# A change to a kernel

A Trainium2 kernel in Tile. Each change is traced through the code before it is run; then its result is given, and at the end why.

## The inputs

From the reference program:

~~~python
D_MODEL = 1024
BATCH = 1
SEQ = 1024
DEPTH = 2
HEAD_DIM = 64
NSA_HEADS = 8
NSA_KV_HEADS = 2
CMP_LEN = 32
CMP_STRIDE = 16
SEL_LEN = 64
SEL_TOPK = 16
NSA_WINDOW = 512
SWA_HEADS = 8
SWA_KV_HEADS = 2
SWA_WINDOW = 128
Q_BLOCK = 128
MLSTM_HEADS = 4
MLSTM_QK_DIM = 128
MLSTM_V_DIM = 256
MLSTM_CHUNK = 64
CONV_WIDTH = 4
FFN_HIDDEN = -(-8 * D_MODEL // (3 * 256)) * 256
RMS_EPS = 1e-6
NEG_INF = -1e30
FORCE_SCORE = 1e9
NSA_REP = NSA_HEADS // NSA_KV_HEADS
SWA_REP = SWA_HEADS // SWA_KV_HEADS
AB_SPLITS = (NSA_HEADS * HEAD_DIM,) + (NSA_KV_HEADS * HEAD_DIM,) * 6 + (NSA_HEADS * 3, SWA_HEADS * HEAD_DIM, SWA_KV_HEADS * HEAD_DIM, SWA_KV_HEADS * HEAD_DIM)
AB_IN = sum(AB_SPLITS)
AB_MIX = (NSA_HEADS + SWA_HEADS) * HEAD_DIM
C_SPLITS = (2 * MLSTM_HEADS * MLSTM_QK_DIM, MLSTM_HEADS * MLSTM_V_DIM, MLSTM_HEADS * MLSTM_V_DIM, MLSTM_HEADS, MLSTM_HEADS)
C_IN = sum(C_SPLITS)
C_MIX = MLSTM_HEADS * MLSTM_V_DIM
kernel_name = 'nsa_swasink_mlstm_hybrid'
~~~

The reference program's inputs, by name, type and shape:

~~~text
x: float32 [1, 1024, 1024]
norm_mix: float32 [2, 1024]
norm_ffn: float32 [2, 1024]
ffn_w_gate: float32 [2, 1024, 2816]
ffn_w_up: float32 [2, 1024, 2816]
ffn_w_down: float32 [2, 2816, 1024]
ab_w_in: float32 [1, 1024, 2072]
ab_gate_bias: float32 [1, 24]
nsa_pos_k: float32 [1, 32, 64]
nsa_pos_v: float32 [1, 32, 64]
nsa_cmp_k_w1: float32 [1, 2048, 64]
nsa_cmp_k_w2: float32 [1, 64, 64]
nsa_cmp_v_w1: float32 [1, 2048, 64]
nsa_cmp_v_w2: float32 [1, 64, 64]
swa_sinks: float32 [1, 8]
ab_w_out: float32 [1, 1024, 1024]
c_w_in: float32 [1, 1024, 3080]
c_conv_w: float32 [1, 4, 1024]
c_conv_b: float32 [1, 1024]
c_igate_bias: float32 [1, 4]
c_fgate_bias: float32 [1, 4]
c_w_out: float32 [1, 1024, 1024]
final_norm: float32 [1024]
~~~

## The kernel

This version passes the check below. Parts that the changes do not touch are left out, as marked.

~~~python
import numpy as np
import concourse.bass as bass
# ... lines 3 to 8 stand in the diff
OP = mybir.AluOpType
AX = mybir.AxisListType
PSUM = bass.MemoryType.PSUM
D, T, P, H5 = 1024, 1024, 128, 512
NC = D // P
# ... lines 14 to 20 stand in the diff
        self.tc, self.nc, self.a, self.out = tc, tc.nc, a, out
    def page(self, tag, name, dt=F32, w=H5):
        n = PAGES[tag]
# ... lines 24 to 32 stand in the diff
        self.wp = ctx.enter_context(tc.tile_pool(name="wp", bufs=2))
        self.pg = ctx.enter_context(tc.tile_pool(name="pg", bufs=1))
        self.sm = ctx.enter_context(tc.tile_pool(name="sm", bufs=4))
        self.ps = ctx.enter_context(tc.tile_pool(name="ps", bufs=4, space=PSUM))
        self.dr = ctx.enter_context(tc.tile_pool(name="dr", bufs=1, space=bass.MemoryType.DRAM))
    def consts(self):
        nc, a = self.nc, self.a
        self.ident = self.cst.tile([P, P], F32, name="ident")
# ... lines 41 to 50 left out
        at = 0
# ... lines 52 to 66 left out
    def v(self, name, i):
        c = self.col[name] + i
        return self.vec[:, c:c + 1]
    def hi_copy(self, out, in_, eng="pool"):
        nc = self.nc
        if eng == "pool":
            nc.gpsimd.tensor_scalar(out, in_, 1.0, 0.0, op0=OP.mult, op1=OP.add)
        elif eng == "act":
            nc.scalar.copy(out, in_)
        else:
            nc.vector.tensor_copy(out, in_)
    def lo_sub(self, out, in_, hi):
        self.nc.vector.tensor_tensor(out, in_, hi.bitcast(F32), op=OP.subtract)
    def load_w(self, src, kc, width=256):
        nc = self.nc
        st = self.wp.tile([P, 8, 256], F32, name="ws", tag="ws")
        nc.sync.dma_start(st[:, :kc, :width], src.rearrange("(k p) n -> p k n", p=P))
        return [st[:, :kc, i:min(i + P, width)] for i in range(0, width, P)]
    def split_w(self, st):
        nc = self.nc
        kc, n = st.shape[1], st.shape[2]
        w = self.wp.tile([P, 2, 8, P], F32R, name="whl", tag="whl")
        self.w_i = getattr(self, "w_i", 0) + 1
        self.hi_copy(w[:, 0, :kc, :n], st, "act" if self.w_i % 2 else "pool")
        self.lo_sub(w[:, 1, :kc, :n], st, w[:, 0, :kc, :n])
        return w
    def product(self, ps, w, xs, start=True, stop=True):
        nc = self.nc
        n = len(xs)
        for k, (xh, xl) in enumerate(xs):
            nc.tensor.matmul(ps, w[:, 0, k], xh, start=(start and k == 0), stop=False)
            nc.tensor.matmul(ps, w[:, 0, k], xl, start=False, stop=False)
            nc.tensor.matmul(ps, w[:, 1, k], xh, start=False, stop=(stop and k == n - 1))
    def norm_begin(self):
        self.xs = [[None] * NC for _ in range(2)]
        self.sq = [None, None]
# ... lines 103 to 109 left out
        self.xs[hf][c] = (xh, xl)
        self.square(h, hf)
    def square(self, h, hf):
        nc = self.nc
        if self.sq[hf] is None:
            self.sq[hf] = self.cst.tile([P, H5], F32, name="sqa", tag=f"rb{hf}", bufs=1)
# ... lines 116 to 123 left out
        for hf in range(2):
# ... lines 125 to 136 left out
    def times_r(self, out, ps, hf, scale=1.0):
        nc = self.nc
        if scale == 1.0:
            nc.vector.tensor_tensor(out, ps, self.rb[hf], op=OP.mult)
        else:
            nc.vector.scalar_tensor_tensor(out, ps, scale, self.rb[hf], op0=OP.mult, op1=OP.mult)
    def begin(self):
        nc, a = self.nc, self.a
# ... lines 145 to 162 stand in the diff
                self.norm_chunk(h, hf, c, "nm", 0)
        self.norm_end()
    def attn_consts(self):
        nc, a = self.nc, self.a
        self.mk = self.at.tile([P, 5, P], F32R, name="mk")
        mk = self.mk.bitcast(F32)
# ... lines 169 to 179 stand in the diff
            nc.gpsimd.affine_select(self.mk8, self.mk8, [[-1, 4]], OP.not_equal, 1.0, base=-4 * k,
                                    channel_multiplier=1)
        self.pat = self.at.tile([P, 3], F32, name="pat")
        nc.vector.memset(self.pat, 1.0)
        nc.gpsimd.affine_select(self.pat, self.pat, [[-8, 3]], OP.is_ge, 0.0, base=-64, channel_multiplier=1)
        nc.gpsimd.affine_select(self.pat, self.pat, [[8, 3]], OP.is_ge, 0.0, base=71, channel_multiplier=-1)
        self.sink = self.at.tile([P, 8], F32, name="sink")
        s = a["swa_sinks"]
        nc.sync.dma_start(self.sink, bass.AP(tensor=s.tensor, offset=s.offset, ap=[[0, P], [1, 8]]))
        self.gbias = self.at.tile([24, 1], F32, name="gbias")
        nc.sync.dma_start(self.gbias, self.flat(a["ab_gate_bias"]).rearrange("(p o) -> p o", o=1))
        self.lg = self.at.tile([P, 8, 24], F32, name="lg")
    def build_k(self, kf, br, hf):
        nc = self.nc
        for g in range(2):
            ka = self.page("h" if br < 2 else "k", "ka", F32R)
            kb = self.page("h" if br < 2 else "k", "kb", F32R)
            s = slice(64 * g, 64 * g + 64)
            self.hi_copy(ka[0:64], kf[s], "pool")
            self.hi_copy(ka[64:128], kf[s], "act")
            self.lo_sub(kb[0:64], kf[s], ka[s])
            i = br + 1 if br < 2 else 0
            nc.scalar.copy(kb[64:88], self.pat[64:88, i:i + 1].to_broadcast([24, H5]))
            self.K[br, g, hf] = (ka, kb)
    def build_v(self, vf, br, hf):
        nc = self.nc
        p = self.tmp_ps()
        for j in range(4):
            nc.tensor.transpose(p[:, j * P:(j + 1) * P], vf[:, j * P:(j + 1) * P], self.ident)
        pv = p.rearrange("p (j g d) -> p j g d", j=4, g=2)
        for g in range(2):
            vt = self.page("k", "vt", F32R)
            vv = vt.rearrange("p (j h d) -> p j h d", j=4, h=2)
            nc.scalar.copy(vv[:, :, 0], pv[:, :, g])
            nc.vector.tensor_tensor(vv[:, :, 1], pv[:, :, g], vv[:, :, 0].bitcast(F32), op=OP.subtract)
            self.V[br, g, hf] = vt
    def ab_in(self):
# ... lines 217 to 223 stand in the diff
            def f(ps, hf):
                q = self.page("w", "qf")
                self.times_r(q, ps, hf, 0.125)
                qh = self.page("w", "qh", F32R)
                ql = self.page("w", "ql", F32R)
# ... lines 229 to 235 stand in the diff
                kf = self.page("w", "kf")
                self.times_r(kf, ps, hf)
                self.build_k(kf, br, hf)
            return f
        def v_tile(br):
            def f(ps, hf):
                vf = self.page("w", "vf")
                self.times_r(vf, ps, hf)
                self.build_v(vf, br, hf)
            return f
        def c_tile(kv):
            def f(ps, hf):
                for g in range(2):
                    if hf == 0:
                        self.kvs[kv, g] = self.page("k", "kvs")
                    s = slice(64 * g, 64 * g + 64)
                    for q in range(2):
                        nc.vector.tensor_tensor(self.kvs[kv, g][64 * q:64 * q + 64, hf * 256:(hf + 1) * 256],
                                                ps[s, q::2], self.rb[hf][s, q::2], op=OP.mult)
                if hf:
                    self.compress(kv)
            return f
        def g_tile(ps, hf):
            z = self.page("w", "gz")[0:24]
            self.nc.vector.tensor_tensor(z, ps[0:24], self.rb[hf][0:24], op=OP.mult)
            nc.vector.tensor_scalar(z, z, self.gbias, None, op0=OP.add)
            self.log_sigmoid(z, z)
            p = self.tmp_ps()
# ... lines 264 to 276 stand in the diff
                nc.sync.dma_start(st[:, :, :width], w_in[:, c0:c0 + width].rearrange("(k p) n -> p k n", p=P))
                ws = [st[:, :, :P]]
            else:
                ws = self.load_w(w_in[:, c0:c0 + width], NC)
            for w, f in zip(ws, fs):
                w = self.split_w(w)
                for hf in range(2):
# ... lines 284 to 289 stand in the diff
        t = self.page("w", "lst")[0:n]
        nc.vector.scalar_tensor_tensor(t, z, -1.0, z, op0=OP.mult, op1=OP.min)
        nc.scalar.activation(t, t, AF.Exp)
        nc.scalar.activation(t, t, AF.Ln, bias=1.0)
        nc.vector.scalar_tensor_tensor(out, z, 0.0, t, op0=OP.min, op1=OP.subtract)
    def compress(self, kv):
        nc, a = self.nc, self.a
        nb = 63
        w1 = self.wp.tile([P, 16, 64], F32, name="cw1", tag="ws")
# ... lines 299 to 305 stand in the diff
        post = self.at.tile([P, 16], F32, name="post", tag=f"post{kv}")
        nc.vector.tensor_copy(post, pp[:, :16])
        ps = self.tmp_ps()
        for i in range(16):
            nc.tensor.matmul(ps[:64, 128:129], w1[:, i], post[:, i:i + 1], start=(i == 0), stop=(i == 15))
        bias = self.at.tile([64, 1], F32, name="cbias", tag=f"cbias{kv}")
        nc.vector.tensor_copy(bias, ps[:64, 128:129])
        for g in range(2):
# ... lines 314 to 319 left out
            po = self.tmp_ps()
            if kv == 0:
                nc.tensor.matmul(po[:64, :nb], w2, s, start=True, stop=True)
                ka = self.at.tile([P, P], F32R, name=f"kac{g}")
                kb = self.at.tile([P, P], F32R, name=f"kbc{g}")
# ... lines 325 to 331 left out
            else:
                nc.tensor.matmul(po[:nb, :64], s, w2, start=True, stop=True)
                vt = self.at.tile([P, P], F32R, name=f"vtc{g}")
                nc.vector.memset(vt.bitcast(F32), 0.0)
                nc.scalar.copy(vt[:nb, 0:64], po[:nb, :64])
                nc.vector.tensor_tensor(vt[:nb, 64:128], po[:nb, :64], vt[:nb, 0:64].bitcast(F32), op=OP.subtract)
                self.Vc[g] = vt
# ... lines 339 to 345 stand in the diff
                nc.tensor.matmul(p[:, at:at + n], qa[:, r * P:(r + 1) * P], ka, start=True, stop=False,
                                 skip_group_check=True)
                nc.tensor.matmul(p[:, at:at + n], qb[0:88, r * P:(r + 1) * P], kb[0:88], start=False, stop=True,
                                 skip_group_check=True)
                at += n
            s = p[:, :at]
# ... lines 352 to 354 left out
            else:
                sv = s.rearrange("p (a b) -> p a b", a=mask.shape[1]) if len(mask.shape) == 3 else s
# ... lines 357 to 359 left out
    def key_parts(self, br, g, lo, hi):
        out = []
        while lo <= hi:
            hf = lo // 4
            e = min(hi, hf * 4 + 3)
            ka, kb = self.K[br, g, hf]
            s = slice((lo % 4) * P, (e % 4 + 1) * P)
# ... lines 367 to 388 stand in the diff
            for br in range(2):
                c = slice(4 + 4 * br, 8 + 4 * br)
                first = 0 if br == 0 else max(0, n - 4)
                if two:
                    w = (4 - first) * P
                    self.scores_stats(qa, qb, self.key_parts(br, g, first, 3), w,
                                      None if br == 0 else mk[:, 0:w], nm[:, 0, c], ls[:, 0, c])
                    w = (n - 3) * P
                    self.scores_stats(qa, qb, self.key_parts(br, g, 4, n), w,
                                      mk[:, 640 - w:640], nm[:, 1, c], ls[:, 1, c])
                else:
# ... lines 400 to 405 stand in the diff
                m = sm[:, 0]
                nc.vector.tensor_tensor(m, nm[:, 0], nm[:, 1], op=OP.min)
                d = sm[:, 2:4]
                nc.vector.tensor_tensor(d, m[:, None, :].to_broadcast([P, 2, 12]), nm, op=OP.subtract)
                nc.scalar.activation(d, d, AF.Exp)
                nc.vector.tensor_mul(d, d, ls)
# ... lines 412 to 421 left out
            nc.vector.tensor_tensor(cc.rearrange("p (b r) -> p b r", b=3), lc.rearrange("p (b r) -> p b r", b=3),
                                    gate, op=OP.add)
        else:
            nb = 4
            st = self.sm.tile([P, 2, 4], F32, name="stb")
            nm, ls = st[:, 0], st[:, 1]
            first = max(0, n - 1)
# ... lines 429 to 434 stand in the diff
            nc.vector.scalar_tensor_tensor(m, sink, -1.0, nm, op0=OP.mult, op1=OP.min)
            d = sm[:, 1:3]
            nc.vector.tensor_sub(d[:, 0], m, nm)
            nc.vector.tensor_add(d[:, 1], m, sink)
            nc.scalar.activation(d, d, AF.Exp)
# ... lines 440 to 449 left out
        nc.vector.tensor_tensor(cv[:, :, 1], ccv, cv[:, :, 0].bitcast(F32), op=OP.subtract)
        p = self.tmp_ps("cps")
        nc.tensor.transpose(p[:rows, :P], ct[:, :rows].bitcast(F32), self.ident)
# ... lines 453 to 461 stand in the diff
                    edge = br == 1 and j == n - 4
                    m = self.mk[:, 4] if j == n else self.mk[:, 0] if edge else None
                    ka, kb = self.K[br, g, j // 4]
                    s = slice((j % 4) * P, (j % 4 + 1) * P)
                    todo.append((ka[:, s], kb[:, s], self.V[br, g, j // 4][:, s], m))
        else:
            for j in range(max(0, n - 1), n + 1):
                ka, kb = self.K[2, g, j // 4]
# ... lines 470 to 472 left out
        po = self.acc("po")
        idb = self.identr[:, None, :].to_broadcast([P, 4, P])
        for i, (ka, kb, vt, m) in enumerate(todo):
            sp = self.tmp_ps("st")
            nc.tensor.matmul(sp, ka, qa, start=True, stop=False)
# ... lines 478 to 523 stand in the diff
            ws = self.load_w(w_out[:, c2 * 256:(c2 + 1) * 256], NC)
            for i, w in enumerate(ws):
                c = c2 * 2 + i
                w = self.split_w(w)
                for hf in range(2):
                    h = self.page("h", "h")
                    nc.sync.dma_start(h, self.spill[c][:, hf * H5:(hf + 1) * H5])
                    ps = self.acc()
                    self.product(ps, w, xs[hf])
                    nc.vector.tensor_add(h, h, ps)
                    self.h[hf][c] = h
                    self.norm_chunk(h, hf, c, "nf", layer)
        self.norm_end()
    def ffn(self, layer, last):
# ... lines 538 to 543 stand in the diff
            for m in range(c0, c1, 2):
                wgs = self.load_w(wg[:, m * P:(m + 2) * P], NC)
                wus = self.load_w(wu[:, m * P:(m + 2) * P], NC)
                for i in range(2):
                    wgi, wui = self.split_w(wgs[i]), self.split_w(wus[i])
                    for hf in range(2):
# ... lines 550 to 561 left out
                        self.hi_copy(hh, u, "pool")
                        self.lo_sub(hl, u, hh)
                        hid[m + i, hf] = (hh, hl)
# ... lines 565 to 592 stand in the diff
        st = self.wp.tile([P, 8, 256], F32, name="ws", tag="ws")
        nc.vector.memset(st[:, :, :P], 0.0)
        for j in range(2):
            nc.sync.dma_start(st[:, :, 32 * j:32 * j + 4],
                              w_in[:, 3072 + 4 * j:3076 + 4 * j].rearrange("(k p) n -> p k n", p=P))
        w = self.split_w(st[:, :, :P])
        bias = self.ml.tile([4, 2], F32, name="gb")
        nc.sync.dma_start(bias[:, 0:1], self.flat(a["c_igate_bias"]).rearrange("(p o) -> p o", o=1))
        nc.sync.dma_start(bias[:, 1:2], self.flat(a["c_fgate_bias"]).rearrange("(p o) -> p o", o=1))
# ... lines 602 to 608 stand in the diff
        for hf in range(2):
            nc.vector.memset(rt[hf], 0.0)
            ps = self.acc()
            self.product(ps, w, self.xs[hf])
# ... lines 613 to 618 left out
            M = self.M[hf]
# ... lines 620 to 642 left out
        self.tcol = self.ml.tile([P, 8, 4, 4], F32, name="tcol")
        for hf in range(2):
            p = self.tmp_ps()
            for j in range(4):
                nc.tensor.transpose(p[:, j * P:(j + 1) * P], rt[hf][:, j * P:(j + 1) * P], self.ident)
            for j in range(4):
                nc.vector.tensor_copy(self.tcol[:, hf * 4 + j],
                                      p[:, j * P:(j + 1) * P].rearrange("p (k h) -> p k h", k=4)[:, :, 0:4])
# ... lines 651 to 657 stand in the diff
        for h in range(4):
            nc.tensor.matmul(p[:, h * 8:h * 8 + 8], sel[:, h], dec, start=True, stop=True)
        self.dec = self.ml.tile([P, 4, 8], F32, name="decb")
        nc.vector.tensor_copy(self.dec.rearrange("p a b -> p (a b)"), p[:, :32])
        self.sel = sel
    def c_body(self):
# ... lines 664 to 675 stand in the diff
                raw = self.page("w", "raw", w=515)
# ... lines 677 to 683 left out
                nc.vector.tensor_scalar(y, raw[:, 0:512], self.v("cw", m), None, op0=OP.mult)
                for j in range(1, 4):
                    nc.vector.scalar_tensor_tensor(y, raw[:, j:j + 512], self.v("cw", j * 8 + m), y,
                                                   op0=OP.mult, op1=OP.add)
                nc.scalar.activation(y, y, AF.Silu, bias=self.v("cb", m))
# ... lines 689 to 703 stand in the diff
                vf = self.page("w", "vf")
                self.times_r(vf, ps, hf)
                p = self.tmp_ps()
                for j in range(4):
                    nc.tensor.transpose(p[:, j * P:(j + 1) * P], vf[:, j * P:(j + 1) * P], self.ident)
# ... lines 709 to 749 stand in the diff
        s = slice(j * P, (j + 1) * P)
        if n == 0:
            self.C = {}
        if n < 7:
            pk = self.tmp_ps()
            for h in range(4):
                nc.tensor.transpose(pk[:, h * P:(h + 1) * P], self.qk[4 + h, hf][:, s], self.ident)
            kw = self.page("w", "kw")
# ... lines 758 to 770 stand in the diff
                nc.scalar.activation(num, pi, AF.Copy, scale=self.tcol[:, n, 1, h:h + 1])
                nc.vector.tensor_add(num, num, pn)
            else:
# ... lines 774 to 785 stand in the diff
                                                   self.dec[:, h, n:n + 1], pc, op0=OP.mult, op1=OP.add)
# ... lines 787 to 834 stand in the diff
            self.setup(ctx)
            self.consts()
            self.begin()
            self.mixer_ab()
# ... lines 839 to 852 stand in the diff
        arrays[f"in_{name}"] = x
        args[name] = nc.dram_tensor(f"in_{name}", x.shape, mybir.dt.from_np(x.dtype), kind="ExternalInput").ap()
    out = nc.dram_tensor("out", (1, T, D), F32, kind="ExternalOutput").ap()
# ... lines 856 to 859 left out
~~~

## The check

Each version is built for the chip and then run in the instruction-level simulator with its race detector on. The run must end, and the outputs must be finite and agree with the reference within bounds. A version can fail by a data race, a semaphore race, a deadlock, NaN or inf, wrong values, a read of memory that it has not written, or a refusal by the build. The simulator fills memory that was never written with NaN and refuses most reads of bytes that still belong to an earlier tile. Tile gives a tile its slot at its first write; tiles of one tag take their slots in the order in which the code first writes them, while other ready work may be reordered; a deadlock over slots is found when the kernel is built. The race detector takes semaphore waits and drains, with what follows from them, as order. Queue order serves between TensorE's matmuls and transposes, except in the row-tile case below; on another engine it does not order a compute instruction's write after an earlier compute instruction's read, whatever the distance. It also counts as data races, when nothing orders them, two engines on one PSUM bank and 32-partition quadrant, reads included; two matmuls from different row tiles of one tiling mode into one bank and quadrant; and two Pool instructions in which different Q7 cores both read or both write the same 16 partitions, the cores being counted from each operand's start partition. A wait on an engine's compute instruction covers its earlier compute instructions. Most reads of SBUF or PSUM bytes last written under another tensor's name are refused, padding included.

## Change 1, to the kernel above

~~~diff
--- before.py
+++ after.py
@@ -3,6 +3,7 @@
 import concourse.tile as tile
 from concourse import mybir
 from concourse.masks import make_identity
+from itertools import chain
 F32 = mybir.dt.float32
 F32R = mybir.dt.float32r
 AF = mybir.ActivationFunctionType
@@ -14,7 +15,8 @@
 FFN = 2816
 NEG = -1e30
 EPS = 1e-6
-PAGES = {"x": 32, "h": 16, "k": 20, "w": 14}
+ORDER = (3, 2, 1, 0)
+PAGES = {"x": 32, "h": 16, "k": 20, "w": 10, "q": 8}
 PAGE = 516
 class Net:
     def __init__(self, tc, a, out):
@@ -24,9 +26,9 @@
         t = self.pg.tile([P, H5 if tag in "xh" else PAGE], dt, name=name, tag=tag, bufs=n)
         return t[:, :w]
     def acc(self, name="acc"):
-        return self.ps.tile([P, H5], F32, name=name, tag="acc")
+        return self.ps.tile([P, H5], F32, name=name, tag="acc", bufs=2)
     def tmp_ps(self, name="tp"):
-        return self.ps.tile([P, H5], F32, name=name, tag="tp")
+        return self.ps.tile([P, H5], F32, name=name, tag="tp", bufs=3)
     def setup(self, ctx):
         tc, nc = self.tc, self.nc
         self.cst = ctx.enter_context(tc.tile_pool(name="cst", bufs=1))
@@ -145,18 +147,17 @@
         self.spill = self.dr.tile([NC, P, T], F32, name="spill")
         self.norm_begin()
         x = a["x"].rearrange("b t d -> (b t) d")
+        xt = {}
         for hf in range(2):
-            xt = []
             for i in range(2):
-                st = self.wp.tile([P, 8, 256], F32, name="ws", tag="ws")
-                sv = st.rearrange("p a b -> p (a b)").rearrange("p (t d) -> p t d", t=2)
-                r = hf * H5 + i * 256
-                nc.sync.dma_start(sv, x[r:r + 256].rearrange("(t p) d -> p t d", p=P))
-                xt += [sv[:, 0], sv[:, 1]]
+                for j in range(4):
+                    t = xt[hf, i, j] = self.page("k", "xt")
+                    nc.sync.dma_start(t, x[hf * H5 + j * P:hf * H5 + (j + 1) * P, i * H5:(i + 1) * H5])
+        for hf in range(2):
             for c in range(NC):
                 p = self.tmp_ps()
                 for j in range(4):
-                    nc.tensor.transpose(p[:, j * P:(j + 1) * P], xt[j][:, c * P:(c + 1) * P], self.ident)
+                    nc.tensor.transpose(p[:, j * P:(j + 1) * P], xt[hf, c // 4, j][:, c % 4 * P:(c % 4 + 1) * P], self.ident)
                 h = self.page("h", "h0")
                 nc.scalar.copy(h, p)
                 nc.sync.dma_start(self.spill[c][:, hf * H5:(hf + 1) * H5], h)
@@ -169,11 +170,10 @@
         nc.vector.memset(mk, 0.0)
         nc.gpsimd.affine_select(self.mk[:, 0], mk[:, 0], [[1, P]], OP.is_gt, NEG, base=0, channel_multiplier=-1)
         nc.gpsimd.affine_select(self.mk[:, 4], mk[:, 4], [[-1, P]], OP.is_ge, NEG, base=0, channel_multiplier=1)
-        self.mkc = self.at.tile([P, 8, P], F32R, name="mkc")
+        self.mkc = self.at.tile([P, 184], F32R, name="mkc")
         mkc = self.mkc.bitcast(F32)
         nc.vector.memset(mkc, 0.0)
-        nc.gpsimd.affine_select(self.mkc, mkc, [[P, 8], [-16, P]], OP.is_ge, NEG, base=-31, channel_multiplier=1)
-        nc.gpsimd.affine_select(self.mkc, mkc, [[0, 8], [-1, P]], OP.is_ge, NEG, base=62, channel_multiplier=0)
+        nc.gpsimd.affine_select(self.mkc, mkc, [[-16, 184]], OP.is_ge, NEG, base=56 * 16 - 31, channel_multiplier=1)
         self.mk8 = self.at.tile([24, 4], F32, name="mk8")
         nc.vector.memset(self.mk8, 0.0)
         for k in range(6):
@@ -217,7 +217,7 @@
         nc, a = self.nc, self.a
         w_in = a["ab_w_in"][0]
         self.K, self.V = {}, {}
-        self.qs = self.dr.tile([2, 2, H5, T], F32, name="qs")
+        self.qs = self.dr.tile([2, 8, 2, 64, T], F32, name="qs")
         self.kvs = {}
         QA, KC, VC, KS, VS, KW, VW, G, QB, KB, VB = (0, 512, 640, 768, 896, 1024, 1152, 1280, 1304, 1816, 1944)
         def q_tile(kind, mt):
@@ -229,7 +229,7 @@
                 self.hi_copy(qh, q, "act")
                 self.lo_sub(ql, q, qh)
                 for i, t in enumerate((qh, ql)):
-                    nc.sync.dma_start(self.qs[kind, i, mt * P:(mt + 1) * P, hf * H5:(hf + 1) * H5], t.bitcast(F32))
+                    nc.sync.dma_start(self.qs[kind, 2 * mt:2 * mt + 2, i, :, hf * H5:(hf + 1) * H5], t.bitcast(F32))
             return f
         def k_tile(br):
             def f(ps, hf):
@@ -264,13 +264,7 @@
             for j in range(4):
                 nc.tensor.transpose(p[:, j * 24:j * 24 + 24], z[:, j * P:(j + 1) * P], self.ident[:24, :24])
             nc.vector.tensor_copy(self.lg[:, hf * 4:hf * 4 + 4].rearrange("p a b -> p (a b)"), p[:, :96])
-        plan = [(KC, 256, [c_tile(0), c_tile(1)]),
-                (QB, 256, [q_tile(1, 0), q_tile(1, 1)]), (QB + 256, 256, [q_tile(1, 2), q_tile(1, 3)]),
-                (KB, 256, [k_tile(2), v_tile(2)]),
-                (G, 24, [g_tile]),
-                (QA, 256, [q_tile(0, 0), q_tile(0, 1)]), (QA + 256, 256, [q_tile(0, 2), q_tile(0, 3)]),
-                (KS, 256, [k_tile(0), v_tile(0)]), (KW, 256, [k_tile(1), v_tile(1)])]
-        for c0, width, fs in plan:
+        def part(c0, width, fs):
             if width < P:
                 st = self.wp.tile([P, 8, 256], F32, name="ws", tag="ws")
                 nc.vector.memset(st[:, :, :P], 0.0)
@@ -284,6 +278,12 @@
                     ps = self.acc()
                     self.product(ps, w, self.xs[hf])
                     f(ps, hf)
+                yield
+        first = [(KC, 256, [c_tile(0), c_tile(1)]), (KS, 256, [k_tile(0), v_tile(0)]),
+                 (KW, 256, [k_tile(1), v_tile(1)]), (G, 24, [g_tile]), (QA, 256, [q_tile(0, 0), q_tile(0, 1)])]
+        second = [(QA + 256, 256, [q_tile(0, 2), q_tile(0, 3)]), (QB, 256, [q_tile(1, 0), q_tile(1, 1)]),
+                  (QB + 256, 256, [q_tile(1, 2), q_tile(1, 3)]), (KB, 256, [k_tile(2), v_tile(2)])]
+        return [chain(*[part(*x) for x in xs]) for xs in (first, second)]
     def log_sigmoid(self, out, z):
         nc = self.nc
         n, w = z.shape[0], z.free_size() if hasattr(z, "free_size") else z.shape[1]
@@ -299,7 +299,7 @@
         nc.sync.dma_start(w1, a["nsa_cmp_k_w1" if kv == 0 else "nsa_cmp_v_w1"][0].rearrange("(i q) e -> q i e", q=P))
         w2 = self.at.tile([64, 64], F32, name="cw2", tag=f"cw2{kv}")
         nc.sync.dma_start(w2, a["nsa_cmp_k_w2" if kv == 0 else "nsa_cmp_v_w2"][0])
-        pos = self.at.tile([16, P], F32, name="pos", tag=f"pos{kv}")
+        pos = self.page("w", "pos")[0:16, 0:P]
         nc.sync.dma_start(pos, a["nsa_pos_k" if kv == 0 else "nsa_pos_v"][0].rearrange("(i q) d -> i (q d)", q=2))
         pp = self.tmp_ps()
         nc.tensor.transpose(pp[:, :16], pos, self.ident[:16, :16])
@@ -339,7 +339,7 @@
     def scores_stats(self, qa, qb, parts, width, mask, nm, ls):
         nc = self.nc
         for r in range(4):
-            p = self.tmp_ps("sps")
+            p = self.ps.tile([P, H5], F32, name="sps", tag="ts", bufs=3)
             at = 0
             for ka, kb in parts:
                 n = ka.shape[1]
@@ -367,22 +367,24 @@
             out.append((ka[:, s], kb[:, s]))
             lo = e + 1
         return out
-    def block(self, kind, g, n):
+    def block(self, kind, g, n, big):
         nc = self.nc
         hf, nn = divmod(n, 4)
-        qa = self.page("x", "qa", F32R)
-        qb = self.page("x", "qb", F32R)
-        for i, dst in enumerate((qa[0:64], qa[64:128], qb[0:64])):
-            src = self.qs[kind, i % 2, g * 256:(g + 1) * 256, n * P:(n + 1) * P]
-            nc.sync.dma_start(dst.bitcast(F32).rearrange("d (r q) -> d r q", r=4), src.rearrange("(r d) q -> d r q", d=64))
+        qa = self.page("q", "qa", F32R)
+        qb = self.page("q", "qb", F32R)
+        src = self.qs[kind, 4 * g:4 * g + 4, :, :, n * P:(n + 1) * P]
+        nc.sync.dma_start(qa.bitcast(F32).rearrange("p (r q) -> p r q", r=4), src.rearrange("r i d q -> (i d) r q"))
+        nc.sync.dma_start(qb[0:64].bitcast(F32).rearrange("p (r q) -> p r q", r=4),
+                          src[:, 0].rearrange("r d q -> d r q"))
         nc.gpsimd.memset(qb[64:128].bitcast(F32), 0.0)
+        yield
         mk = self.mk.bitcast(F32).rearrange("p a b -> p (a b)")
         if kind == 0:
             st = self.sm.tile([P, 2, 2, 12], F32, name="st")
             nm, ls = st[:, 0], st[:, 1]
             two = n >= 4
             self.scores_stats(qa, qb, [(self.Kc[g][0][:, :64], self.Kc[g][1][:, :64])], 64,
-                              self.mkc.bitcast(F32)[:, n, :64], nm[:, 0, 0:4], ls[:, 0, 0:4])
+                              self.mkc.bitcast(F32)[:, 56 - 8 * n:120 - 8 * n], nm[:, 0, 0:4], ls[:, 0, 0:4])
             if two:
                 nc.vector.memset(nm[:, 1, 0:4], 1e20)
                 nc.vector.memset(ls[:, 1, 0:4], 0.0)
@@ -400,6 +402,7 @@
                     w = (n + 1) * P
                     self.scores_stats(qa, qb, self.key_parts(br, g, 0, n), w,
                                       mk[:, 640 - w:640], nm[:, 0, c], ls[:, 0, c])
+            yield
             nb = 12
             sm = self.sm.tile([P, 4, 12], F32, name="stc")
             if two:
@@ -429,6 +432,7 @@
             w = (n - first + 1) * P
             m3 = self.mk.bitcast(F32)
             self.scores_stats(qa, qb, self.key_parts(2, g, first, n), w, m3[:, 0:5:4] if n else m3[:, 4], nm, ls)
+            yield
             sm = self.sm.tile([P, 4, 4], F32, name="stcb")
             sink = self.sink[:, g * 4:(g + 1) * 4]
             m = sm[:, 0]
@@ -453,9 +457,10 @@
         nc.vector.tensor_tensor(qb[64:64 + rows].rearrange("p (r q) -> p r q", r=4),
                                 p[:rows, None, :P].to_broadcast([rows, 4, P]), self.mk8[:rows, :, None].to_broadcast([rows, 4, P]),
                                 op=OP.mult)
+        yield
         todo = []
         if kind == 0:
-            todo.append((self.Kc[g][0], self.Kc[g][1], self.Vc[g], self.mkc[:, n]))
+            todo.append((self.Kc[g][0], self.Kc[g][1], self.Vc[g], self.mkc[:, 56 - 8 * n:184 - 8 * n]))
             for br in range(2):
                 first = 0 if br == 0 else max(0, n - 4)
                 for j in range(first, n + 1):
@@ -478,46 +483,58 @@
             nc.tensor.matmul(sp, kb[0:88], qb[0:88], start=False, stop=m is None)
             if m is not None:
                 nc.tensor.matmul(sp.rearrange("p (r q) -> p r q", r=4), m, idb, start=False, stop=True)
-            e = self.page("w", "e")
+            e = self.page(big, "e")
             nc.scalar.activation(e, sp, AF.Exp)
-            eh = self.page("w", "eh", F32R)
-            el = self.page("w", "el", F32R)
+            eh = self.page(big, "eh", F32R)
+            el = self.page(big, "el", F32R)
             self.hi_copy(eh, e, "pool")
             self.lo_sub(el, e, eh)
             nc.tensor.matmul(po, vt, eh, start=(i == 0), stop=False)
             nc.tensor.matmul(po, vt, el, start=False, stop=(i == len(todo) - 1))
         t = self.page("w", "ot")
         nc.scalar.copy(t[0:64], po[64:128])
-        for r in range(4):
-            c = kind * 4 + 2 * g + r // 2
-            if (c, hf) not in self.o:
-                self.o[c, hf] = self.page("x", "o")
-            half = slice(64 * (r % 2), 64 * (r % 2) + 64)
-            nc.vector.tensor_tensor(self.o[c, hf][half, nn * P:(nn + 1) * P], po[0:64, r * P:(r + 1) * P],
-                                    t[0:64, r * P:(r + 1) * P], op=OP.add)
+        nc.vector.tensor_tensor(t[0:64], po[0:64], t[0:64], op=OP.add)
+        o = self.page("w", "o", F32R)
+        nc.scalar.copy(o[0:64], t[0:64])
+        self.lo_sub(o[64:128], t[0:64], o[0:64])
+        h0 = kind * 8 + 4 * g
+        nc.sync.dma_start(self.os[h0:h0 + 4, :, :, n * P:(n + 1) * P].rearrange("r i d q -> (i d) r q"),
+                          o.bitcast(F32).rearrange("p (r q) -> p r q", r=4))
+    def blocks(self, todo):
+        live = [None] * 4
+        for b in list(todo) + [None] * 3:
+            live = [self.block(*b) if b else None] + live[:3]
+            for i in ORDER:
+                if live[i]:
+                    next(live[i], None)
+            yield
     def mixer_ab(self):
         nc, tc = self.nc, self.tc
         self.Kc, self.Vc, self.o = {}, {}, {}
         with tc.tile_pool(name="at", bufs=1) as self.at:
             self.attn_consts()
-            self.ab_in()
+            self.os = self.dr.tile([16, 2, 64, T], F32, name="os")
+            first, second = self.ab_in()
+            for _ in first:
+                pass
             with tc.issue_after(self.last_silu.ins):
                 nc.scalar.preload_act_table_set("natural_log_exp_and_others")
-            for kind in (1, 0):
-                for g in range(2):
-                    for n in range(8):
-                        self.block(kind, g, n)
-        self.mix_out(self.a["ab_w_out"][0], 0)
-    def mix_out(self, w_out, layer):
-        nc = self.nc
+            todo = [(0, 0, n, "k") for n in range(8)]
+            for n in range(8):
+                todo += [(0, 1, n, "x"), (1, 0, n, "x"), (1, 1, n, "x")]
+            for _ in self.blocks(todo):
+                next(second, None)
         xs = [[None] * NC for _ in range(2)]
-        for hf in range(2):
-            for c in range(NC):
-                oh = self.page("k" if hf == 0 or c < 2 else "x", "oh", F32R)
-                ol = self.page("k" if hf == 0 or c < 2 else "x", "ol", F32R)
-                self.hi_copy(oh, self.o[c, hf], "pool")
-                self.lo_sub(ol, self.o[c, hf], oh)
-                xs[hf][c] = (oh, ol)
+        for c in (0, 1, 4, 5, 6, 7, 2, 3):
+            for hf in range(2):
+                xs[hf][c] = []
+                for i in range(2):
+                    t = self.page("x" if c in (0, 1, 4) else "k", "oh", F32R)
+                    nc.sync.dma_start(t.bitcast(F32), self.os[2 * c:2 * c + 2, i, :, hf * H5:(hf + 1) * H5])
+                    xs[hf][c].append(t)
+        self.mix_out(self.a["ab_w_out"][0], 0, xs)
+    def mix_out(self, w_out, layer, xs):
+        nc = self.nc
         self.norm_begin()
         self.h = [[None] * NC for _ in range(2)]
         for c2 in range(4):
@@ -538,6 +555,7 @@
         nc, a = self.nc, self.a
         wg, wu, wd = (a[f"ffn_w_{n}"][layer] for n in ("gate", "up", "down"))
         xs = self.xs
+        self.hg = {}
         groups = [(i, min(i + 4, 22)) for i in range(0, 22, 4)]
         for c0, c1 in groups:
             hid = {}
@@ -565,28 +583,40 @@
             final = c1 == 22
             if final:
                 self.norm_begin()
-            for c2 in range(4):
-                ws = self.load_w(wd[c0 * P:c1 * P, c2 * 256:(c2 + 1) * 256], c1 - c0)
-                for i, w in enumerate(ws):
-                    c = c2 * 2 + i
-                    w = self.split_w(w)
-                    for hf in range(2):
-                        ps = self.acc()
-                        self.product(ps, w, [hid[k, hf] for k in range(c0, c1)])
-                        h = self.h[hf][c]
-                        nc.vector.tensor_add(h, h, ps)
-                        if final:
-                            if last:
+            for hfs in ((0,), (1,)) if final and last else ((0, 1),):
+                for c2 in range(4):
+                    ws = self.load_w(wd[c0 * P:c1 * P, c2 * 256:(c2 + 1) * 256], c1 - c0)
+                    for i, w in enumerate(ws):
+                        c = c2 * 2 + i
+                        w = self.split_w(w)
+                        for hf in hfs:
+                            ps = self.acc()
+                            self.product(ps, w, [hid[k, hf] for k in range(c0, c1)])
+                            h = self.h[hf][c]
+                            nc.vector.tensor_add(h, h, ps)
+                            if final and last:
                                 self.square(h, hf)
-                            else:
+                                t = self.hg[hf, c] = self.page("x", "hg")
+                                nc.gpsimd.tensor_scalar(t, h, self.v("fin", c), 0.0, op0=OP.mult, op1=OP.add)
+                            elif final:
                                 nc.sync.dma_start(self.spill[c][:, hf * H5:(hf + 1) * H5], h)
                                 self.norm_chunk(h, hf, c, "nm", layer + 1)
+                if len(hfs) == 1:
+                    self.finish(hfs[0])
         if not last:
             self.norm_end()
     def mixer_c(self):
         with self.tc.tile_pool(name="ml", bufs=1) as self.ml:
             self.c_body()
-        self.mix_out(self.a["c_w_out"][0], 1)
+        xs = [[None] * NC for _ in range(2)]
+        for hf in range(2):
+            for c in range(NC):
+                oh = self.page("k" if hf == 0 or c < 2 else "x", "oh", F32R)
+                ol = self.page("k" if hf == 0 or c < 2 else "x", "ol", F32R)
+                self.hi_copy(oh, self.o[c, hf], "pool")
+                self.lo_sub(ol, self.o[c, hf], oh)
+                xs[hf][c] = (oh, ol)
+        self.mix_out(self.a["c_w_out"][0], 1, xs)
     def c_gates(self):
         nc, a = self.nc, self.a
         w_in = a["c_w_in"][0]
@@ -602,7 +632,7 @@
         rt = [self.page("k", "rt") for _ in range(2)]
         row = lambda name: [self.page("w", name)[0:4] for _ in range(2)]
         zi, lf, bc, u = row("zi"), row("lf"), row("bc"), row("u")
-        self.M = [self.ml.tile([4, H5], F32, name=f"M{hf}") for hf in range(2)]
+        self.M = [self.page("q", f"M{hf}")[0:4] for hf in range(2)]
         mp = self.ml.tile([4, 8], F32, name="mp")
         mL = self.ml.tile([4, 8], F32, name="mL")
         nc.vector.memset(mp[:, 0:1], 0.0)
@@ -651,7 +681,7 @@
         dec = self.ml.tile([4, 8], F32, name="dec")
         nc.vector.tensor_sub(dec, mp, mL)
         nc.scalar.activation(dec, dec, AF.Exp)
-        sel = self.ml.tile([4, 4, P], F32, name="sel")
+        sel = self.page("q", "sel")[0:4].rearrange("p (a b) -> p a b", a=4)
         nc.vector.memset(sel, 0.0)
         nc.gpsimd.affine_select(sel, sel, [[-1, 4], [0, P]], OP.not_equal, 1.0, base=0, channel_multiplier=1)
         p = self.tmp_ps()
@@ -664,12 +694,9 @@
         nc, a = self.nc, self.a
         w_in = a["c_w_in"][0]
         self.c_gates()
-        self.qk = {}
-        for m in range(8):
-            if m % 2 == 0:
-                ws = self.load_w(w_in[:, m * P:(m + 2) * P], NC)
+        self.qk, self.va, self.o = {}, {}, {}
+        def qk_tile(w, m):
             raws = []
-            w = self.split_w(ws[m % 2])
             for hf in range(2):
                 ps = self.acc()
                 self.product(ps, w, self.xs[hf])
@@ -689,15 +716,11 @@
                 if m >= 4:
                     nc.gpsimd.tensor_scalar(y, y, 128.0 ** -0.5, 0.0, op0=OP.mult, op1=OP.add)
                 self.qk[m, hf] = y
-        self.va = {}
         for n in range(8):
             for i in range(2):
                 self.va[n, i] = self.page("k", "va", w=PAGE).rearrange("p (h d) -> p h d", h=2)
                 nc.gpsimd.memset(self.va[n, i][:, :, 256:257], 1.0)
-        for m in range(8):
-            if m % 2 == 0:
-                ws = self.load_w(w_in[:, 1024 + m * P:1024 + (m + 2) * P], NC)
-            w = self.split_w(ws[m % 2])
+        def v_tile(w, m):
             for hf in range(2):
                 ps = self.acc()
                 self.product(ps, w, self.xs[hf])
@@ -709,41 +732,48 @@
                 for j in range(4):
                     dst = self.va[hf * 4 + j, m // 4][:, (m // 2) % 2, (m % 2) * P:(m % 2 + 1) * P]
                     nc.scalar.copy(dst, p[:, j * P:(j + 1) * P])
+        for m in range(0, 8, 2):
+            for c0, f in ((0, qk_tile), (1024, v_tile)):
+                ws = self.load_w(w_in[:, c0 + m * P:c0 + (m + 2) * P], NC)
+                for i in range(2):
+                    f(self.split_w(ws[i]), m + i)
         self.ogs = self.dr.tile([NC, P, T], F32, name="ogs")
-        for m in range(8):
-            if m % 2 == 0:
-                ws = self.load_w(w_in[:, 2048 + m * P:2048 + (m + 2) * P], NC)
-            w = self.split_w(ws[m % 2])
-            for hf in range(2):
-                ps = self.acc()
-                self.product(ps, w, self.xs[hf])
-                og = self.page("w", "og")
-                self.times_r(og, ps, hf)
-                nc.scalar.activation(og, og, AF.Sigmoid)
-                nc.sync.dma_start(self.ogs[m][:, hf * H5:(hf + 1) * H5], og)
-        self.o = {}
-        pt = {}
         for hf in range(2):
-            for h in range(4):
-                p = self.tmp_ps()
-                nc.tensor.matmul(p, self.sel[:, h], self.M[hf], start=True, stop=True)
-                e = self.page("x", "e")
-                for j in range(4):
-                    n = hf * 4 + j
-                    s = slice(j * P, (j + 1) * P)
-                    nc.vector.tensor_scalar(e[:, s], p[:, s], self.tcol[:, n, 0, h:h + 1], 0.0,
-                                            op0=OP.subtract, op1=OP.max)
-                nc.scalar.activation(e, e, AF.Exp, scale=-1.0)
-                ev = e.rearrange("p (c t) -> p c t", c=4)
-                nc.gpsimd.affine_select(ev, ev, [[0, 4], [1, P]], OP.is_ge, 0.0, base=0, channel_multiplier=-1)
-                ps = self.tmp_ps()
-                for j in range(4):
-                    s = slice(j * P, (j + 1) * P)
-                    nc.tensor.matmul(ps[:, s], self.qk[4 + h, hf][:, s], self.qk[h, hf][:, s], start=True, stop=True)
-                nc.vector.tensor_mul(e, ps, e)
-                pt[hf, h] = e
+            pt = self.c_intra(hf)
+            nums = []
             for j in range(4):
-                self.c_chunk(hf, j, pt)
+                nums.append(self.c_chunk(hf, j, pt))
+                ws = self.load_w(w_in[:, 2048 + 2 * j * P:2048 + (2 * j + 2) * P], NC)
+                for i in range(2):
+                    ps = self.acc()
+                    self.product(ps, self.split_w(ws[i]), self.xs[hf])
+                    og = self.page("q", "og")
+                    self.times_r(og, ps, hf)
+                    nc.scalar.activation(og, og, AF.Sigmoid)
+                    nc.sync.dma_start(self.ogs[2 * j + i][:, hf * H5:(hf + 1) * H5], og)
+            for j in range(4):
+                self.c_gate(hf, j, nums[j])
+    def c_intra(self, hf):
+        nc = self.nc
+        pt = []
+        for h in range(4):
+            p = self.tmp_ps()
+            nc.tensor.matmul(p, self.sel[:, h], self.M[hf], start=True, stop=True)
+            e = self.page("k" if hf == 0 else "x", "e")
+            for j in range(4):
+                s = slice(j * P, (j + 1) * P)
+                nc.vector.tensor_scalar(e[:, s], p[:, s], self.tcol[:, hf * 4 + j, 0, h:h + 1], 0.0,
+                                        op0=OP.subtract, op1=OP.max)
+            nc.scalar.activation(e, e, AF.Exp, scale=-1.0)
+            ev = e.rearrange("p (c t) -> p c t", c=4)
+            nc.gpsimd.affine_select(ev, ev, [[0, 4], [1, P]], OP.is_ge, 0.0, base=0, channel_multiplier=-1)
+            ps = self.tmp_ps()
+            for j in range(4):
+                s = slice(j * P, (j + 1) * P)
+                nc.tensor.matmul(ps[:, s], self.qk[4 + h, hf][:, s], self.qk[h, hf][:, s], start=True, stop=True)
+            nc.vector.tensor_mul(e, ps, e)
+            pt.append(e)
+        return pt
     def c_chunk(self, hf, j, pt):
         nc = self.nc
         n = hf * 4 + j
@@ -758,13 +788,13 @@
             for h in range(4):
                 nc.scalar.activation(kw[:, h * P:(h + 1) * P], pk[:, h * P:(h + 1) * P], AF.Copy,
                                      scale=self.tcol[:, n, 3, h:h + 1])
-        nums = []
+        nums = [self.page("w", "num", w=PAGE) for _ in range(2)]
         den = self.sm.tile([P, 2, 4], F32, name="den")
         for h in range(4):
             va = self.va[n, h // 2][:, h % 2, 0:257]
             pn = self.acc("pn")[:, :257]
-            nc.tensor.matmul(pn, pt[hf, h][:, s], va, start=True, stop=True)
-            num = self.page("w", "num", w=257)
+            nc.tensor.matmul(pn, pt[h][:, s], va, start=True, stop=True)
+            num = nums[h // 2][:, h % 2 * 258:h % 2 * 258 + 257]
             if n:
                 pi = self.tmp_ps()[:, :257]
                 nc.tensor.matmul(pi, self.qk[h, hf][:, s], self.C[h][:, 0:257], start=True, stop=True)
@@ -774,12 +804,13 @@
                 nc.vector.tensor_copy(num, pn)
             nc.vector.scalar_tensor_tensor(den[:, 0, h:h + 1], num[:, 256:257], -1.0, num[:, 256:257],
                                            op0=OP.mult, op1=OP.max)
-            nums.append(num)
             if n < 7:
                 pc = self.tmp_ps()[:, :257]
                 nc.tensor.matmul(pc, kw[:, h * P:(h + 1) * P], va, start=True, stop=True)
                 if n == 0:
-                    self.C[h] = self.ml.tile([P, 258], F32, name=f"C{h}")
+                    if h % 2 == 0:
+                        cp = self.page("q", "C", w=PAGE)
+                    self.C[h] = cp[:, h % 2 * 258:h % 2 * 258 + 258]
                     nc.vector.tensor_copy(self.C[h][:, 0:257], pc)
                 else:
                     nc.vector.scalar_tensor_tensor(self.C[h][:, 0:257], self.C[h][:, 0:257],
@@ -787,48 +818,52 @@
         nc.vector.tensor_tensor(den[:, 1], den[:, 0], self.tcol[:, n, 2], op=OP.max)
         nc.vector.reciprocal(den[:, 1], den[:, 1])
         for h in range(4):
-            nc.vector.tensor_scalar(nums[h][:, 0:256], nums[h][:, 0:256], den[:, 1, h:h + 1], None, op0=OP.mult)
+            num = nums[h // 2][:, h % 2 * 258:h % 2 * 258 + 256]
+            nc.vector.tensor_scalar(num, num, den[:, 1, h:h + 1], None, op0=OP.mult)
+        return nums
+    def c_gate(self, hf, j, nums):
+        nc = self.nc
+        n = hf * 4 + j
+        s = slice(j * P, (j + 1) * P)
         og = self.wp.tile([P, NC, P], F32, name="ogt", tag="ws")
         nc.sync.dma_start(og, self.ogs[:, :, n * P:(n + 1) * P].rearrange("c p t -> p c t"))
         for half in range(2):
             p = self.tmp_ps()
             for i in range(4):
                 c = half * 4 + i
-                nc.tensor.transpose(p[:, i * P:(i + 1) * P], nums[c // 2][:, (c % 2) * P:(c % 2 + 1) * P], self.ident)
+                at = (c // 2) % 2 * 258 + c % 2 * P
+                nc.tensor.transpose(p[:, i * P:(i + 1) * P], nums[c // 4][:, at:at + P], self.ident)
             for i in range(4):
                 c = half * 4 + i
                 if (c, hf) not in self.o:
                     self.o[c, hf] = self.page("x", "oc")
                 nc.vector.tensor_tensor(self.o[c, hf][:, s], p[:, i * P:(i + 1) * P], og[:, c], op=OP.mult)
-    def finish(self):
+    def finish(self, hf):
         nc = self.nc
         ones1 = self.ones[:, 0:1]
         p = self.acc("fin")
-        for n in range(8):
-            nc.tensor.matmul(p[:, n:n + 1], self.sq[n // 4][:, (n % 4) * P:(n % 4 + 1) * P], ones1, start=True, stop=True)
-        sm = self.cst.tile([P, 3, 8], F32, name="fr")
+        for j in range(4):
+            nc.tensor.matmul(p[:, j:j + 1], self.sq[hf][:, j * P:(j + 1) * P], ones1, start=True, stop=True)
+        sm = self.sm.tile([P, 3, 4], F32, name="fr", bufs=1)
         m, r0, r = sm[:, 0], sm[:, 1], sm[:, 2]
-        nc.vector.tensor_scalar(m, p[:, :8], 1.0 / D, EPS, op0=OP.mult, op1=OP.add)
+        nc.vector.tensor_scalar(m, p[:, :4], 1.0 / D, EPS, op0=OP.mult, op1=OP.add)
         nc.scalar.activation(r0, m, AF.Ln)
         nc.scalar.activation(r0, r0, AF.Exp, scale=-0.5)
         nc.vector.tensor_mul(m, m, r0)
         nc.vector.scalar_tensor_tensor(m, m, -0.5, r0, op0=OP.mult, op1=OP.mult)
         nc.vector.scalar_tensor_tensor(r, m, 1.5, r0, op0=OP.add, op1=OP.mult)
-        hg = {}
-        for hf in range(2):
-            for c in range(NC):
-                t = self.page("x", "hg")
-                nc.gpsimd.tensor_scalar(t, self.h[hf][c], self.v("fin", c), 0.0, op0=OP.mult, op1=OP.add)
-                hg[hf, c] = t
-        for n in range(8):
-            o = self.page("k", "out0"), self.page("k", "out1")
+        for j in range(4):
+            n = hf * 4 + j
             for i in range(2):
+                o = self.page("k", "out")
                 pt = self.tmp_ps()
-                for j in range(4):
-                    nc.tensor.transpose(pt[:, j * P:(j + 1) * P],
-                                        hg[n // 4, i * 4 + j][:, (n % 4) * P:(n % 4 + 1) * P], self.ident)
-                nc.scalar.activation(o[i], pt, AF.Copy, scale=r[:, n:n + 1])
-                nc.sync.dma_start(self.out[0, n * P:(n + 1) * P, i * H5:(i + 1) * H5], o[i])
+                for q in range(4):
+                    nc.tensor.transpose(pt[:, q * P:(q + 1) * P], self.hg[hf, i * 4 + q][:, j * P:(j + 1) * P], self.ident)
+                if i:
+                    nc.scalar.activation(o, pt, AF.Copy, scale=r[:, j:j + 1])
+                else:
+                    nc.vector.tensor_scalar(o, pt, r[:, j:j + 1], None, op0=OP.mult)
+                nc.sync.dma_start(self.out[0, n * P:(n + 1) * P, i * H5:(i + 1) * H5], o)
     def run(self):
         from contextlib import ExitStack
         with ExitStack() as ctx:
@@ -839,14 +874,13 @@
             self.ffn(0, False)
             self.mixer_c()
             self.ffn(1, True)
-            self.finish()
 _INS = ["x", "norm_mix", "norm_ffn", "ffn_w_gate", "ffn_w_up", "ffn_w_down", "ab_w_in", "ab_gate_bias", "nsa_pos_k",
         "nsa_pos_v", "nsa_cmp_k_w1", "nsa_cmp_k_w2", "nsa_cmp_v_w1", "nsa_cmp_v_w2", "swa_sinks", "ab_w_out", "c_w_in",
         "c_conv_w", "c_conv_b", "c_igate_bias", "c_fgate_bias", "c_w_out", "final_norm"]
 def kernel(**inputs):
     import concourse.bacc as bacc
     from concourse.bass_utils import run_bass_kernel_spmd
-    nc = bacc.Bacc("TRN2", target_bir_lowering=False, num_devices=1, dynamic_dma_scratch_size=4096)
+    nc = bacc.Bacc("TRN2", target_bir_lowering=False, num_devices=1, dynamic_dma_scratch_size=2048)
     arrays, args = {}, {}
     for name in _INS:
         x = np.ascontiguousarray(inputs[name])
~~~

### Trace

1. The diff in order.
- Import of `chain`; `ORDER`; `PAGES` gives "w" 10 pages instead of 14 and adds "q" with 8; "k" stays at 20.
- PSUM: `acc` bufs 2, `tp` bufs 3, a new tag `ts` with 3 in `scores_stats`.
- `begin`: x arrives in 16 "k" pages instead of `ws`.
- `mkc` shrinks to a [P, 184] sliding mask.
- `qs` becomes [2, 8, 2, 64, T].
- `ab_in` returns two generators, `first` and `second`.
- `pos` moves to a "w" page.
- `block` becomes a generator with three yields; `e`, `eh`, `el` use tag `big`; its result goes to DRAM `os`.
- `blocks` runs four blocks in a pipeline; `mixer_ab` interleaves `second`.
- `mix_out` takes `xs`; `ffn` and `finish` are split by half.
- `mixer_c`: `M`, `sel`, `C`, `og` in "q", `num` pages paired, `c_intra` and `c_gate` split out.
- The DMA scratch drops from 4096 to 2048.

2. PSUM: 2 + 3 + 3 = 8 tiles of [P, 512] fp32, one 2 KiB bank each. The pool's own bufs=4 is overridden at each printed `tile` call. Eight banks per partition exist, so this fits.

3. SBUF growth: four more 516-word pages, each padded to a multiple of 32 bytes, are 4 × 2080 = 8320 bytes. Against that, `mkc` falls by 4096 − 736 = 3360, the two `pos` tiles by 1024, `fr` a little, the scratch by 2048. The net is about 1.8 KB upward during `at`. Pools with left-out tiles prevent an exact total, so no refusal follows from it.

4. `mkc`: for block n the old value kept column c when c' = p − 31 + 128n − 16c ≥ 0. The new slice starts at 56 − 8n, so the index is x = 56 − 8n + c, and the fill tests 896 − 31 + p − 16x = p − 31 + 128n − 16c. These are equal. The old second fill masked columns c > 62. At n = 7, p = 127, c = 63 the value is 127 − 31 + 896 − 1008 = −16, which is masked; larger c is lower still. The slice ends at 184 − 8n ≤ 184. The mask is right.

5. `qs` layout: `q_tile` writes heads 2mt and 2mt+1 with part i; the reader takes heads 4g..4g+3 as `(i d) r q`, so hi lands in partitions 0..63 and lo in 64..127. The earlier three DMAs put part 0 in `qa[0:64]`, part 1 in `qa[64:128]`, part 0 in `qb[0:64]`. The same holds now. The write pairs a [2, 64, 512] destination with a [128, 512] source; element counts and order agree, and whether the builder insists on like shapes is not printed.

6. Pipeline schedule. `live = [new] + live[:3]`, with every live block advanced once per iteration. Block b runs stage 0 in iteration b, stage 1 in b+1, stage 2 in b+2, stage 3 (the `e`, `eh`, `el` loop) in b+3. After each iteration, `next(second, None)` runs one weight tile, since `yield` stands in the `for w, f` loop. `second` has 8 tiles: two `q_tile(0, ·)`, four `q_tile(1, ·)`, `k_tile(2)`, `v_tile(2)`. Thus `k_tile(2)` is written after iteration 6 and `v_tile(2)` after iteration 7.

7. Are the inputs there in time? Block 8, `(0, 1, 0, "x")`, loads head group 1 in iteration 8; its q tiles came after iterations 0 and 1. Block 9 uses K[2] in iteration 10. Tag "x" is needed by block 8 in iteration 11, and `xs` is last read after iteration 7. Tag "q" holds two pages for each of four live blocks, which is 8. All of these close.

8. Tag "k", 20 slots. `first` leaves behind the `vt` pages of `build_v` for br 0 and 1: 2 br × 2 g × 2 hf = 8. The four `kvs` pages are finished by `compress`. Blocks 0 to 7 carry `big = "k"`, so their stage 3, in iterations 3 to 10, also takes "k" pages.
- Iterations 3 to 6 (blocks 0 to 3): 8 held, 12 to cycle through.
- After iteration 6, `build_k` with br = 2 takes `self.page("h" if br < 2 else "k", ...)`: ka and kb × 2 g × 2 hf = 8. Held: 16.
- Iteration 7 (block 4): 4 slots to cycle through, and three pages per key tile can be recycled.
- After iteration 7, `build_v(vf, 2, hf)` takes 2 g × 2 hf = 4. Held: 20.
- Iteration 8: block 5, `(0, 0, 5, "k")`, asks for `e = self.page(big, "e")`, a 21st tile.

9. Question: can any of the 20 be released before block 5's `e`?
- V[0, 0, 0] and V[0, 0, 1]: br 0 has `first = 0`, so blocks 5, 6 and 7 read both.
- V[1, 0, 0]: first = n − 4, which is 3 at n = 7, so block 7 still reads key tile 3 in half 0. V[1, 0, 1] serves n ≥ 4 up to 7.
- V[0, 1, ·] and V[1, 1, ·]: read by group 1 blocks, from block 8 on.
- K[2] (8 pages) and V[2] (4 pages): read by the kind 1 blocks, from block 9 on; block 9's scores come in iteration 10. n runs to 7 for both groups, so both halves are read late.
Every one of the 20 has its last reader in block 5 or later.

10. Could order rescue this? First writes of one tag take their slots in code order, and the 20 pages are first written before block 5's `e`. Block 5's `po` matmuls need `eh` and `el`, which need `e`. Block 7's reads, which would free the group 0 pages, are accompanied by its own "k" pages, queued behind block 5's. Readers of the other 16 pages take x-tag pages, but a release needs the last reader. The last readers of V[·, 1, ·], K[2] and V[2] are blocks near the end of `todo`; their "q" pages qa and qb can be granted only after block 5's are released, eight slots serving four blocks, and block 5's qa is read by its stage 3. So the cycle is closed: `e` waits for a release that waits for block 5.

11. Remaining places. `C` occupies two "q" pages, `M` two and `sel` one, five of eight, leaving three for `og`. `num` takes two pages for each of four chunks, 8 of the 10 "w" pages, with `kw` between; `nums` is freed by `c_gate`, so 8 + 1 fits. `finish(0)` runs before half 1's wd products, reading `sq[0]` and `hg[0]`, both already written. None is reached before the slot cycle.

12. Weighing. The possible builder objections in step 5 rest on unprinted behaviour. The "k" shortage is certain on every schedule, because 20 live tiles fill 20 slots before the next one is requested. The forecast is a slot deadlock found when the kernel is built.

Verdict before the run: it deadlocks (chance of passing: 6 in 100).

### Result

The version deadlocked.

~~~text
DeadlockException: Deadlock detected!
Tile h_6508 (needed by I-6509, InstDMACopy from kernel.py::547) is waiting for a slot of tag 'h' (without tag= or offset=, a tile's tag is its name) of pool 'pg' (bufs=16); all of that tag's slots are held by ka_759, ka_765, ka_798, ka_804, ka_921, ka_927, ka_960, ka_966, kb_760, kb_766, kb_799, kb_805, kb_922, kb_928, kb_961, kb_967.
Tile qa_3468 (needed by I-3470, InstDMACopy from kernel.py::376) is waiting for a slot of tag 'q' of pool 'pg' (bufs=8); all of that tag's slots are held by qa_2241, qa_2544, qa_2884, qa_3231, qb_2242, qb_2545, qb_2885, qb_3232.
Tile whl_6651 (needed by I-6652, InstTensorScalarPtr from kernel.py::75) is waiting for a slot of tag 'whl' (without tag= or offset=, a tile's tag is its name) of pool 'wp' (bufs=2); all of that tag's slots are held by whl_6505, whl_6576.
Tile e_2973 (needed by I-2974, InstActivation from kernel.py::487) is waiting for a slot of tag 'k' of pool 'pg' (bufs=20); all of that tag's slots are held by ka_2581, ka_2587, ka_2620, ka_2626, kb_2582, kb_2588, kb_2621, kb_2627, vt_1007, vt_1010, vt_1045, vt_1048, vt_2924, vt_2927, vt_2962, vt_2965, vt_845, vt_848, vt_883, vt_886.
Tile st_3003 (needed by I-3004, InstMatmult from kernel.py::482) is waiting for a slot of tag 'tp' of pool 'ps' (bufs=3); all of that tag's slots are held by st_2969, st_2981, st_2992.
Tile ws_6945 (needed by I-6946, InstDMACopy from kernel.py::85) is waiting for a slot of tag 'ws' (without tag= or offset=, a tile's tag is its name) of pool 'wp' (bufs=2); all of that tag's slots are held by ws_6649, ws_6797.
If the tiles on a line above must be live at the same time, raise bufs= for their tag or give some of them another tag.
  line 890, in kernel: with tile.TileContext(nc) as tc:
~~~

## Trying a fix

Steps 8 to 10 found this: `e_2973` is block 5's request on tag 'k', whose 20 holders are eight `ka`/`kb` pages of K[2] and twelve `vt` pages. Blocks 5 to 7 need another tag; 'x' is free of `xs` readers by then.

~~~diff
--- before.py
+++ after.py
@@ -520,5 +520,5 @@
             with tc.issue_after(self.last_silu.ins):
                 nc.scalar.preload_act_table_set("natural_log_exp_and_others")
-            todo = [(0, 0, n, "k") for n in range(8)]
+            todo = [(0, 0, n, "k" if n < 5 else "x") for n in range(8)]
             for n in range(8):
                 todo += [(0, 1, n, "x"), (1, 0, n, "x"), (1, 1, n, "x")]
~~~

Block 4 works in iteration 7 with 16 'k' pages held and four to cycle; `v_tile(2)` then takes those four. Blocks 5 to 7 start their `e` loops in iterations 8 to 10, after every `xs` reader in `second`, so 'x' can release. No page is added. The risk is a second fault hidden behind this one, likely in left-out users of the ten 'w' pages in `c_gates` or `c_body`. Chance of passing: 73 in 100.

The patched version passed the check.

The run confirms that blocks 5 to 7 find their pages in "x" and that the remaining slot requests can all be met. The feared shortage of "w" did not occur; that fear rested on left-out lines. The patch cures the fault and adds no page. It ties those three blocks to the release of `xs`. Tag "w", which `e` used before, was another candidate, untried; nothing was run on a chip.

## Why change 1 failed

The deciding rule is the check's, that tiles of one tag are first written in code order, together with Tile's, that a slot comes free only after its tile's last use. Before the change the same twenty long-lived pages exactly filled "k", but `e`, `eh` and `el` cycled in "w", so no attention block asked "k" for a page while they were held.

On a chip. The build stops while the instructions are being ordered, so no program exists and nothing reaches a chip.

The trace in hindsight. The forecast was right, and steps 8 to 10 decided it. One phrase is false. Step 10 puts the last readers of K[2] and V[2] at "blocks near the end of `todo`"; the half 0 pages of branch 2 end with n = 4, blocks 21 and 22 of 0 to 31. They still come after block 9, so the cycle stands. Step 8's release of the `kvs` pages rested on left-out lines of `compress`, and the message confirms it, as none is listed. Step 5's doubt about DMA shapes is settled by the patched version, which keeps those lines. Step 3's space sum and step 11 also leaned on left-out lines.

To carry over. When work is interleaved as generators and scratch tiles move to another tag, count that tag's long-lived tiles at each turn, including those the interleaved producer adds. Then check that some slot is released by an instruction which does not wait behind the next request.
